# A change to a kernel

A Trainium2 kernel in Tile. Each change is traced through the code before it is run; then its result is given, and at the end why.

## The inputs

From the reference program:

~~~python
D_MODEL = 1024
BATCH = 1
SEQ = 256
DEPTH = 2
GRID_W = 64
CTX_LEN = 256
F32 = jnp.float32
N_EVEN = (DEPTH + 1) // 2
N_ODD = DEPTH // 2
A_HEADS = 4
A_DK = 128
A_DV = 128
A_WIDTH = A_HEADS * A_DK
A_CHUNK = 64
A_IN = 5 * A_WIDTH
B_HEADS = 8
B_KV_HEADS = 2
B_HEAD_DIM = 64
B_QW = B_HEADS * B_HEAD_DIM
B_KVW = B_KV_HEADS * B_HEAD_DIM
B_IN = B_QW + 2 * B_KVW
B_WINDOW = 128
B_BLOCK = 128
ROPE_BASE = 10000.0
EVEN_IN = A_IN + B_IN
EVEN_OUT = A_HEADS * A_DV + B_QW
C_GROUP = 16
C_GROUPS = 32
C_WIDTH = C_GROUP * C_GROUPS
C_STATE = 64
R_HEADS = 8
R_HEAD = 64
R_WIDTH = R_HEADS * R_HEAD
R_LORA_W = 64
R_LORA_A = 64
R_LORA_G = 128
R_SPLITS = (R_WIDTH, R_WIDTH, R_WIDTH, R_LORA_W, R_LORA_W, R_LORA_A, R_LORA_A, R_LORA_G)
R_IN = sum(R_SPLITS)
ODD_IN = C_WIDTH + R_IN
ODD_OUT = C_WIDTH + R_WIDTH
D_FF = 2816
N_EXPERTS = 8
TOP_K = 2
E_FF = 2816
DEEPNORM_ALPHA = (2 * DEPTH) ** 0.25
DEEPNORM_BETA = (8 * DEPTH) ** -0.25
LN_EPS = 1e-5
RWKV_GN_EPS = 64e-5
~~~

The reference program's inputs, by name, type and shape:

~~~text
x: float32 [1, 256, 1024]
c: float32 [1, 1024]
ctx: float32 [1, 256, 1024]
c_ctx: float32 [1024]
ada_w: float32 [2, 1024, 6144]
ada_b: float32 [2, 6144]
ln_g: float32 [2, 2, 1024]
ln_b: float32 [2, 2, 1024]
ev_w_in: float32 [1, 1024, 3328]
ev_w_out: float32 [1, 1024, 1024]
hg_lb: float32 [1, 512]
hg_norm_g: float32 [1, 512]
attn_sink: float32 [1, 8]
ffn_w_gate: float32 [1, 1024, 2816]
ffn_w_up: float32 [1, 1024, 2816]
ffn_w_down: float32 [1, 2816, 1024]
od_w_in: float32 [1, 1024, 2432]
od_w_out: float32 [1, 1024, 1024]
s5_lam_re: float32 [1, 2, 32, 64]
s5_lam_im: float32 [1, 2, 32, 64]
s5_log_dt: float32 [1, 2, 32]
s5_b_re: float32 [1, 32, 64, 16]
s5_b_im: float32 [1, 32, 64, 16]
s5_c_re: float32 [1, 32, 16, 64]
s5_c_im: float32 [1, 32, 16, 64]
s5_d: float32 [1, 512]
s5_glu_w: float32 [1, 512, 512]
rwkv_mu: float32 [1, 1920]
rwkv_w0: float32 [1, 2, 512]
rwkv_w2: float32 [1, 2, 64, 512]
rwkv_a0: float32 [1, 2, 512]
rwkv_a2: float32 [1, 2, 64, 512]
rwkv_g2: float32 [1, 128, 512]
rwkv_k_k: float32 [1, 512]
rwkv_k_a: float32 [1, 512]
rwkv_r_k: float32 [1, 8, 64]
rwkv_ln_g: float32 [1, 512]
rwkv_ln_b: float32 [1, 512]
moe_router_w: float32 [1, 1024, 8]
moe_router_b: float32 [1, 8]
moe_w_gate: float32 [1, 8, 1024, 2816]
moe_w_up: float32 [1, 8, 1024, 2816]
moe_w_down: float32 [1, 8, 2816, 1024]
~~~

## The kernel

This version passes the check below. Parts that the changes do not touch are left out, as marked.

~~~python
from contextlib import ExitStack
import numpy as np
import concourse.bass as bass
import concourse.tile as tile
from concourse import mybir
F32 = mybir.dt.float32
F32R = mybir.dt.float32r
I32 = mybir.dt.int32
U32 = mybir.dt.uint32
AF = mybir.ActivationFunctionType
OP = mybir.AluOpType
AX = mybir.AxisListType
PSUM = bass.MemoryType.PSUM
D = 1024
# ... lines 15 to 19 left out
MRAW = 8
# ... lines 21 to 101 left out
def constants():
# ... lines 103 to 110 left out
    neg[:, 0] = np.where(i[None] <= i[:, None], 0.0, -1e30)
    neg[:, 1] = np.where(i[None] >= i[:, None], 0.0, -1e30)
# ... lines 113 to 120 left out
    inv = (np.float32(10000.0) ** (-np.arange(16, dtype=np.float32) / np.float32(16))).astype(np.float32)
    ang = np.concatenate([(pos // 64).astype(np.float32)[:, None] * inv,
                          (pos % 64).astype(np.float32)[:, None] * inv], -1)
# ... lines 124 to 129 left out
    same = (i[:, None] // 64 == i[None] // 64)
# ... lines 131 to 143 left out
class Build:
# ... lines 145 to 150 left out
        if self.dumps is not None and name in self.a:
            self.nc.sync.dma_start(self.a[name], ap)
    def mm(self, out, lhsT, rhs, start, stop):
        self.nc.tensor.matmul(out, lhsT, rhs, start=start, stop=stop, skip_group_check=True)
# ... lines 155 to 157 left out
    def evac(self, out, in_):
        self.flip ^= 1
        if self.flip:
            self.nc.scalar.copy(out, in_)
        else:
            self.nc.vector.tensor_copy(out, in_)
# ... lines 164 to 174 left out
    def rstd(self, pool, var, n, eps, op=OP.add):
        V = self.nc.vector
        t = pool.tile([128, 4, n], F32, name="nwt", tag=f"nwt{n}", bufs=2)
        v, y, w, s = (t[:, i] for i in range(4))
        V.tensor_scalar(v, var, eps, None, op0=op)
        V.tensor_scalar(s.bitcast(I32), v.bitcast(I32), 1, None, op0=OP.logical_shift_right)
        V.tensor_scalar(y.bitcast(I32), s.bitcast(I32), -1.0, 1597463007.0, op0=OP.mult, op1=OP.add)
        for _ in range(3):
# ... lines 183 to 193 left out
    def gemm(self, out, raw, xh, xl, order=None):
# ... lines 195 to 197 left out
        for n, k in enumerate(order):
# ... lines 199 to 202 left out
    def rows(self, out, raws, act, tiles, first=True, last=True):
        for j, (n, raw) in enumerate(raws):
# ... lines 205 to 211 left out
    def gate_rows(self, pool, m, c, streams=(0, 1), bank=None):
        g = pool.tile([128, len(streams), D], F32, name="gb", tag="gb", bufs=1)
        for i, s in enumerate(streams):
# ... lines 215 to 221 left out
    def add_rows(self, pool, t, h, p, g, alpha=None, bufs=2):
        V = self.nc.vector
        hs = slice(h * 512, h * 512 + 512)
# ... lines 225 to 228 left out
        V.scalar_tensor_tensor(x, x, alpha, z, op0=OP.mult, op1=OP.add)
# ... lines 230 to 234 left out
    def bank(self, use, name=None):
# ... lines 236 to 243 left out
    def psum_mx(self, name=None):
        return self.bank("mx", name)
    def psum_ax(self, name=None):
        return self.bank("ax", name)
    def run(self):
        tc, nc, a = self.tc, self.nc, self.a
        with ExitStack() as es:
            self.es = es
            self.per = es.enter_context(tc.tile_pool(name="per", bufs=1))
# ... lines 253 to 258 left out
            if self.stop == 'rwkv':
                self.open_x()
                self.phase("dense")
                with tc.tile_pool(name="adap", bufs=1) as self.adap:
                    self.ada_bufs = 2
                    for _ in self.early():
# ... lines 265 to 285 left out
        nc, a, per = self.nc, self.a, self.per
# ... lines 287 to 309 left out
    def ada(self, l, chunks):
        nc, a = self.nc, self.a
        for n in chunks:
# ... lines 313 to 323 left out
            self.evac(row, p)
# ... lines 325 to 334 left out
    def ada_sums(self, l, chunks, streams):
        nc, a = self.nc, self.a
        ns = len(streams)
        for n in chunks:
            acc = self.adap.tile([128, ns, 512], F32, name="adas", tag="adar" if ns == 1 else "adas", bufs=1)
            for s in range(4):
                raw = self.adap.tile([128, 2, 512], F32, name="adaw", tag="adaw", bufs=self.ada_bufs)
                nc.sync.dma_start(raw, a["ada_w"][l, n, :, s * 2:s * 2 + 2])
                for k in range(2):
                    for i, st in enumerate(streams):
# ... lines 345 to 353 left out
            for i, st in enumerate(streams):
# ... lines 355 to 358 left out
                nc.vector.reduce_sum(t, q.rearrange("p (b k) -> p b k", k=128), axis=AX.X)
# ... lines 360 to 362 left out
    def new_h(self):
        return [tuple(self.hp.tile([128, 512], F32R, name=f"h{n}", tag=f"h{n}", bufs=KB) for n in "hl") for _ in range(KB)]
    def make_h(self, hs, rawp, tiles, scale, bias, streams=(0, 1), raws=None, bank=None, blocks=range(KB)):
        nc = self.nc
        V = nc.vector
        lo_, hi_ = streams[0] * 256, streams[-1] * 256 + 256
        nt = hi_ - lo_
        for k in blocks:
# ... lines 371 to 375 left out
            for i, s in enumerate(streams):
# ... lines 377 to 391 left out
    def layer0(self):
# ... lines 393 to 404 left out
        for n in range(2):
            for _ in self.ada(0, [[2, 0], [3, 1]][n]):
                pass
            self.make_h(hs, xp, x0, lambda k, s: m[:, 8 + k, s:s + 1], lambda k, s: m[:, k, s:s + 1], bank=self.psum_mx,
# ... lines 409 to 415 left out
        mp = e2.enter_context(tc.tile_pool(name="mp", bufs=4, side="right"))
# ... lines 417 to 429 left out
        def ahead():
            for _ in attn:
                pass
            out.extend([self.psum_mm(), self.psum_mm(), self.psum_ax(), self.psum_ax()])
            for n in (0, 2, 3):
                self.rows(out, [w_out(0, n)], act, range(4), n == 0, False)
        for h in range(4):
            for _ in self.gla_head(mp, h, block, ahead if h == 3 else None):
# ... lines 438 to 443 left out
        for _ in fill:
# ... lines 445 to 449 left out
        g = self.gate_rows(lp, m, 16, bank=self.psum_mx)
        self.rows(out, [w_out(0, 1)], act, range(4), False, True)
# ... lines 452 to 459 left out
        def second(raws, act, g, alpha):
            out = [self.psum_mm() for _ in range(4)]
            ws = [(n, self.split_w(raw, [128, 2, 512])) for n, raw in raws]
            for s in (1, 0):
                for t in (2 * s, 2 * s + 1):
                    self.rows(out, ws, act, [t])
# ... lines 466 to 480 left out
        def mid(f, pg, pu):
            r = fp.tile([128, 512], F32, name="r", tag="r", bufs=2)
            nc.scalar.activation(r, pg, AF.Silu)
# ... lines 484 to 490 left out
        two = [up(f, slice(256, 512)) for f in range(2)]
        for f in range(2):
            up(f, slice(0, 256), *two[f])
# ... lines 494 to 496 left out
        for n, (f0, f1) in enumerate(parts):
            for f in range(f0, f1):
                if f >= 2:
                    mid(f, *up(f, slice(0, 512))[0])
                next(tail, None)
                for _ in range(3):
                    next(fill, None)
            if n == 0:
                for _ in tail:
                    pass
                g = self.gate_rows(lp, m, 40)
            if n == 3:
                for _ in fill:
                    pass
                hs, norm, tail = self.norm(lp, 0, 1, self.mod[1], 0)
            for h in range(2):
# ... lines 513 to 516 left out
                out = [self.psum_mm() for _ in range(4)]
                for j in pairs:
                    self.rows(out, [w_down(h, j)], act.get, range(4), j == f0 // 2, j == f1 // 2 - 1)
# ... lines 520 to 523 left out
        for _ in tail((2, 3)):
# ... lines 525 to 532 left out
    def to_y(self, b, raw, cols=slice(None)):
# ... lines 534 to 566 left out
    def gla_head(self, mp, h, block, ahead=None):
        nc = self.nc
        V = nc.vector
# ... lines 570 to 573 left out
        V.scalar_tensor_tensor(q, q, 1.0, pq, op0=OP.add, op1=OP.mult)
# ... lines 575 to 595 left out
        def scores(kc, qc):
            pa = self.psum_mx()
            for c in range(4):
                cs = slice(c * 128, c * 128 + 128)
# ... lines 600 to 606 left out
        for n in range(7):
# ... lines 608 to 623 left out
            for d in range(2):
                x = mp.tile([128, 256 // m], F32, name=f"gt{d}", tag=f"gt{d}_{n % 2}", bufs=1)
# ... lines 626 to 630 left out
        S = [{}, {}]
        for i in range(3):
            for d in range(2):
                c, nx = seq[d][i], seq[d][i + 1]
                cs = slice(c * 128, c * 128 + 128)
# ... lines 636 to 643 left out
                else:
                    V.scalar_tensor_tensor(s, S[d][c], tt[d][:, c:c + 1], pt[:, 128:256], op0=OP.mult, op1=OP.add)
                S[d][nx] = s
# ... lines 647 to 650 left out
        V.scalar_tensor_tensor(gs, gs, 1.0, p, op0=OP.add, op1=OP.mult)
        po = self.psum_mx()
        for c in range(4):
            cs = slice(c * 128, c * 128 + 128)
            todo = [(att[:, cs], v[:, c])]
            todo += [(qp[d][:, cs], S[d][c]) for d in range(2) if c in S[d]]
            for n, (l, r) in enumerate(todo):
                self.mm(po[:, cs], l, r, n == 0, n == len(todo) - 1)
        o, sq = t2("go", 1), t2("gsq", 1)
        nc.scalar.copy(o, po)
# ... lines 661 to 663 left out
        for c in range(4):
            cs = slice(c * 128, c * 128 + 128)
# ... lines 666 to 669 left out
        for c in range(4):
            cs = slice(c * 128, c * 128 + 128)
# ... lines 672 to 677 left out
    def attention(self, mp, block):
        nc = self.nc
        V = nc.vector
# ... lines 681 to 703 left out
        h2 = lambda g: slice(g * 64, g * 64 + 64)
        for qt in range(4):
            nk = 2 if qt < 2 else 4
            mask = qt >= 2
            qs = slice(qt * 128, qt * 128 + 128)
            for j in range(4):
                ps = [self.psum_ax() for _ in range(2)]
                for g in range(2):
                    self.mm(ps[g][:, :nk * 128], q[j][h2(g), qs], k[h2(g), :nk * 128], True, not mask)
# ... lines 713 to 718 left out
                for g in range(2):
                    V.tensor_reduce(st[:, 0, g:g + 1], ps[g][:, :nk * 128], axis=AX.X, op=OP.max, negate=True)
# ... lines 721 to 733 left out
                for g in range(2):
# ... lines 735 to 738 left out
                    self.evac(et[:, :nk * 128], pt[:, :nk * 128])
                    ets.append(et)
                po = self.psum_ax()
                for c in range(nk):
                    for g in range(2):
                        self.mm(po[h2(g), :128], v[:, c, h2(g)], ets[g][:, c * 128:c * 128 + 128], c == 0, c == nk - 1)
                self.to_y(4 + j, po[:, :128], qs)
# ... lines 746 to 761 left out
        V = nc.vector
# ... lines 763 to 785 left out
        def tail(tiles=range(4)):
# ... lines 787 to 796 left out
    def layer1(self, hs, e1):
# ... lines 798 to 807 left out
        def block(n, lat=False):
            p = self.psum_mm()
            c = slice(256, 512) if lat else slice(0, 512)
# ... lines 811 to 832 left out
        before, inv = {}, {}
        def unit():
            n = len(before)
            u = n // 2, n % 2
            before[u] = self.unit_before(*u, ra, *self.unit_tiles(ra))
# ... lines 838 to 859 left out
        for what in ORDER:
# ... lines 861 to 864 left out
            elif what == "i":
                for u in ((0, 0), (0, 1)):
                    inv[u] = self.unit_inverse(ru, *u)
# ... lines 868 to 874 left out
        units = self.rwkv_units(ra, ru, before, inv, lambda n: room[n - 6] if n < 9 else self.unit_tiles(rL if n < 12 else ra, n < 12))
        for n, _ in enumerate(units):
# ... lines 877 to 883 left out
        for _ in s5:
# ... lines 885 to 898 left out
        mp = em.enter_context(tc.tile_pool(name="moe", bufs=1))
# ... lines 900 to 908 left out
        self.mraw = em.enter_context(tc.tile_pool(name="mraw", bufs=1, side="right"))
# ... lines 910 to 912 left out
        kp = em.enter_context(tc.tile_pool(name="mk", bufs=1, side="right"))
# ... lines 914 to 924 left out
    def out_proj(self, op, m):
        nc, a = self.nc, self.a
        V = nc.vector
        x = self.lnp.tile([128, 2, D], F32, name="x2")
        self.x[1] = x
        for t, pieces in enumerate(self.TILES):
            for rows, t0, t1 in pieces:
                nc.scalar.dma_start(x[rows, t], self.d_lat[t0:t1])
        g = self.gate_rows(self.lnp, m, 16, (1,))
        out = [[self.psum_mm() for _ in range(2)] for _ in range(2)]
# ... lines 935 to 961 left out
    def early(self):
# ... lines 963 to 968 left out
        for n, _ in enumerate(fill()):
# ... lines 970 to 973 left out
        for _ in ops:
# ... lines 975 to 995 left out
        V = self.nc.vector
# ... lines 997 to 1012 left out
    def s5_params(self, sp, prm):
        nc, a = self.nc, self.a
        V = nc.vector
        one = lambda n, shape: sp.tile(shape, F32, name=n, bufs=1)
# ... lines 1017 to 1063 left out
        reduce(k, r, th, np.pi / 2, 7, 18)
        V.tensor_mul(t1, r, r)
        poly(t2, t1, (-1.9515295891e-4, 8.3321608736e-3, -1.6666654611e-1))
        V.scalar_tensor_tensor(t2, t2, 1.0, r, op0=OP.add, op1=OP.mult)
        poly(t3, t1, (2.443315711809948e-5, -1.388731625493765e-3, 4.166664568298827e-2, -0.5))
        V.tensor_scalar(t3, t3, 1.0, None, op0=OP.add)
        V.tensor_scalar(t1, k, -1.5, 0.25, op0=OP.add, op1=OP.mult)
        V.tensor_scalar(t1, t1, M, None, op0=OP.add)
        V.tensor_scalar(t1, t1, M, None, op0=OP.subtract)
        V.scalar_tensor_tensor(k, t1, -4.0, k, op0=OP.mult, op1=OP.add)
        odd, t5 = x, r
        V.tensor_scalar(odd, k, 1.0, None, op0=OP.is_equal)
        V.tensor_scalar(t5, k, 3.0, None, op0=OP.is_equal)
# ... lines 1077 to 1096 left out
        for n in (1, 2, 4):
            b = lambda ri: pw[:, ri, :, n:n + 1].to_broadcast([128, 32, n])
            self.cmul(sp, pw[:, 0, :, n + 1:2 * n + 1], pw[:, 1, :, n + 1:2 * n + 1], pw[:, 0, :, 1:n + 1], pw[:, 1, :, 1:n + 1],
                      b(0), b(1), [128, 32, n], f"pw{n}_")
# ... lines 1101 to 1134 left out
        for e in range(0, 8, 2):
            cs = slice(e * 4, e * 4 + 8)
# ... lines 1137 to 1150 left out
    def s5_ops(self, sp):
        nc, a = self.nc, self.a
        V = nc.vector
# ... lines 1154 to 1161 left out
        for e in range(8):
            to, half = self.s5_dram[e // 2], e % 2
            ps = slice(e * 2, e * 2 + 2)
# ... lines 1165 to 1186 left out
            pk = self.psum_mx()
            for n, (d, ri) in enumerate(((1, 0), (1, 1), (0, 0), (0, 1))):
                o, k0 = (112, 0) if d == 0 else (0, 1)
                for i in range(4):
                    pr, g = divmod(i, 2)
                    r = slice(g * 64, g * 64 + 64)
# ... lines 1193 to 1207 left out
    def s5(self, sp, yp):
        nc, a, tc = self.nc, self.a, self.tc
        V = nc.vector
        m4 = lambda n, shape: sp.tile(shape, F32, name=n, tag="m4", bufs=2)
        gl = []
        for e in range(8):
# ... lines 1214 to 1228 left out
            pv = self.psum_tp().rearrange("p (a d r c) -> p a d r c", a=2, d=2, r=2)
            for a_ in range(2):
                for d in range(2):
                    for ri in range(2):
                        for g in range(2):
# ... lines 1234 to 1236 left out
                            self.mm(pv[g * 64:g * 64 + 64, a_, d, ri], wb[:, a_, d, ri, g * 64:g * 64 + 64], rhs, True, True)
            ev = lambda ri: E[:, ri].rearrange("p (a d) c -> p a d c", d=2)
            t1, t2, t3, t4 = self.cmul(sp, None, None, ev(0), ev(1), pv[:, :, :, 0], pv[:, :, :, 1], [128, 2, 2, 64], "rt_")
# ... lines 1240 to 1248 left out
            for d in range(2):
                rv = (lambda ap: ap[:, :, ::-1]) if d else (lambda ap: ap)
                for g in range(2):
                    r = slice(g * 64, g * 64 + 64)
# ... lines 1253 to 1306 left out
        V = self.nc.vector
        yh, yl = (y[:, b] for y in self.s_y)
        two = lambda x: x.rearrange("p (a b) -> p a b", b=64)
# ... lines 1310 to 1312 left out
    def rwkv_in(self, e1, rA, rB, block):
        nc, a, tc = self.nc, self.a, self.tc
        V = nc.vector
        rp = e1.enter_context(tc.tile_pool(name="rin", bufs=1))
# ... lines 1317 to 1323 left out
        self.r_tw, self.r_ta, self.r_tg = (rB.tile([128, n], F32, name=f"rt{n_}", tag=f"rt{n_}", bufs=1) for n_, n in enumerate((T, T, 256)))
# ... lines 1325 to 1334 left out
        def prep(n):
# ... lines 1336 to 1340 left out
            ss = slice(1, 2) if lat else slice(0, 2)
# ... lines 1342 to 1354 left out
    def rwkv_prep(self, rA, rp, prep):
        nc, a = self.nc, self.a
        V = nc.vector
        one = lambda n, shape, p=rp: p.tile(shape, F32, name=n, bufs=1)
# ... lines 1359 to 1372 left out
        for n, t in enumerate((self.r_tw, self.r_ta)):
            for d in range(2):
                r1, r2 = slice(d * 64, d * 64 + 64), slice(64 - d * 64, 128 - d * 64)
# ... lines 1376 to 1378 left out
        def lora(d, i):
# ... lines 1380 to 1385 left out
            rows = slice(d * 64, d * 64 + 64)
            ps = []
            for n in range(2):
                p = self.psum_mm()
                self.mm(p, wh[:, n], tt[:, n, d], True, False)
                self.mm(p, wl[rows, n], tt[rows, n, d], False, True)
# ... lines 1392 to 1420 left out
        def keys(i):
# ... lines 1422 to 1424 left out
            p = self.psum_mx()
# ... lines 1426 to 1428 left out
            p = self.psum_mx()
# ... lines 1430 to 1433 left out
        def products(i, kk, parts):
            for d, (aa, ex, en) in enumerate(parts):
                X = rp.tile([128, 8, 4, 64], F32, name="rX", tag="rX", bufs=2)
# ... lines 1437 to 1439 left out
                V.tensor_mul(X[:, :, 0], ch(t), ch(en))
                V.scalar_tensor_tensor(X[:, :, 2, 1:], kko[:, :, 1:], -0.5, ch(ex)[:, :, :63], op0=OP.mult, op1=OP.mult)
                V.tensor_scalar(X[:, :, 2, 0:1], kko[:, :, 0:1], -0.5, None, op0=OP.mult)
                pg = self.psum_mx().rearrange("p (c t) -> p c t", t=64)
                for c in range(8):
                    for h in range(2):
                        hr = slice(h * 64, h * 64 + 64)
                        self.mm(pg[hr, c], X[hr, c, 0], X[hr, c, 2], True, True)
                G = t2("rG", [128, 8, 64], 1)
                V.tensor_mul(G, pg, tri[:, 0, None, :].to_broadcast([128, 8, 64]))
# ... lines 1450 to 1452 left out
                V.tensor_mul(X[:, :, 1], ch(aa), ch(en))
                nc.scalar.copy(X[:, 4:, 3], od(ex, d)[:, 4:])
                V.tensor_copy(self.r_last[:, d, :, i:i + 1], ch(ex)[:, :, 63:64])
                dx = self.d_x[d][:, :, i].rearrange("c p x -> p c x")
                nc.sync.dma_start(dx[:, :4, :192], X[:, :4, :3].rearrange("p c s t -> p c (s t)"))
                nc.sync.dma_start(dx[:, 4:], X[:, 4:].rearrange("p c s t -> p c (s t)"))
# ... lines 1459 to 1468 left out
    def rwkv_values(self, rB):
# ... lines 1470 to 1473 left out
        for t in range(4):
# ... lines 1475 to 1477 left out
            for d, x in enumerate((vt, rev)):
                pt = self.psum_mx()
# ... lines 1480 to 1484 left out
    TILES = [[(slice(0, 128), 64, 192)], [(slice(0, 64), 0, 64), (slice(64, 128), 192, 256)]]
    PLACE = {5: (0, slice(0, 64)), 6: (0, slice(64, 128)), 4: (1, slice(0, 64)), 7: (1, slice(64, 128))}
    def rwkv_gates(self, rV, rB):
        nc, a = self.nc, self.a
        V = nc.vector
# ... lines 1490 to 1497 left out
        for n, pieces in enumerate(self.TILES):
            pg, pb = self.psum_mm(), self.psum_mx()
            f, c = self.r_f[:, n], self.r_c[:, n]
            for rows, t0, t1 in pieces:
                nc.sync.dma_start(c[rows], self.d_v[0][256 + t0:256 + t1])
                self.mm(pg[rows], self.r_tg[:, t0:t1], g2, True, True)
                for i in range(4):
                    self.mm(pb[rows, i * 2:i * 2 + 2], k[:, i, 256 + t0:256 + t1], bd[:, ::64], True, True)
            b = rV.tile([128, 8], F32, name="rbt", tag="rbt", bufs=2)
            nc.scalar.copy(f, pg)
            nc.scalar.copy(b, pb[:, :8])
            hv = lambda x: x.rearrange("p (h v) -> p h v", v=64)
            V.tensor_mul(hv(c), hv(c), b[:, :, None].to_broadcast([128, 8, 64]))
            nc.gpsimd.tensor_add(c, c, ln[1])
            nc.gpsimd.tensor_mul(c, c, f)
            nc.gpsimd.tensor_mul(f, f, ln[0])
    def rwkv_inverse(self, es):
        nc = self.nc
        V = nc.vector
        rp = es.enter_context(self.tc.tile_pool(name="rinv", bufs=1, side="right"))
        M = rp.tile([128, 64, 64], F32, name="rM", bufs=1)
        flat = lambda t: t.rearrange("d c i (h s) t -> (d c i h) (s t)", h=2)
        Mf = M.rearrange("p s t -> p (s t)")
        nc.sync.dma_start(Mf, flat(self.d_g))
        V.memset(Mf[:, ::65], 1.0)
        self.d_w = self.dram.tile([2, 8, 4, 128, 32], F32, name="drw")
        dw = self.d_w.rearrange("d c i (h s) t -> (d c i h) s t", h=2)
        W = rp.tile([128, 32, 32], F32, name="rW", tag="rW", bufs=1)
        nc.scalar.copy(W, M[:, 0:32, 32:64].rearrange("p s t -> p t s"))
        nc.gpsimd.dma_start(dw[:, 32:64], W)
        P = rp.tile([128, 512], F32, name="rP", bufs=1)
        for m in (2, 4, 8, 16):
            nb = 32 // m
            step = 2 * m * 65
            def view(s0, t0, ns, nt):
                full = Mf[:, s0 * 64 + t0:]
                ap = full[:, 0:1]
                return bass.AP(tensor=ap.tensor, offset=ap.offset, ap=[ap.ap[0], [step, nb], [64, ns], [1, nt]])
            Pv = P[:, :nb * m * m].rearrange("p (b s t) -> p b s t", s=m, t=m)
            def tmp():
                t = rp.tile([128, 512], F32, name="rt", tag="rt", bufs=3)
                return t[:, :nb * m * m].rearrange("p (b s t) -> p b s t", s=m, t=m)
            bc = lambda ap, s, u: ap.to_broadcast([128, nb, s, u])
            V.tensor_copy(Pv, view(0, m, m, m))
            for r in range(m - 1):
                w = m - 1 - r
                tv = tmp()
                V.tensor_mul(tv[:, :, :, :w], bc(view(0, m + r, m, 1), m, w), bc(view(m + r, m + r + 1, 1, w), m, w))
                V.tensor_add(Pv[:, :, :, r + 1:], Pv[:, :, :, r + 1:], tv[:, :, :, :w])
            o = view(0, m, m, m)
            V.tensor_copy(o, Pv)
            for r in range(1, m):
                tv = tmp()
                V.tensor_mul(tv[:, :, :r], bc(view(0, r, r, 1), r, m), bc(Pv[:, :, r:r + 1], r, m))
                ov = view(0, m, r, m)
                V.tensor_add(ov, ov, tv[:, :, :r])
        self.d_y = self.dram.tile([2, 8, 4, 128, 64], F32, name="dry")
        nc.scalar.dma_start(flat(self.d_y), Mf)
        W = rp.tile([128, 32, 32], F32, name="rW", tag="rW", bufs=1)
        nc.scalar.copy(W, M[:, 0:32, 0:32].rearrange("p s t -> p t s"))
        nc.scalar.dma_start(dw[:, 0:32], W)
    SEQ = [[0, 1, 2, 3, 4, 5, 6, 7], [3, 2, 1, 0, 7, 6, 5, 4]]
    def unit_tiles(self, pool, apart=False):
        lk = pool.tile([128, 2, 4, 64], F32, name="lk", tag="lk", bufs=3 if apart else 6)
        zh = pool.tile([128, 4, 128], F32, name="zh", tag="zh", bufs=3 if apart else 6)
        return lk, zh
    def unit_before(self, i, d, rp, lk, zh, zp=None):
        nc = self.nc
        V = nc.vector
        tri = self.tri
        h2 = lambda h: slice(h * 64, h * 64 + 64)
        hi = h2(1)
        p128 = lambda n: self.psum_mx(n).rearrange("p (a b) -> p a b", a=4)
        ch = self.SEQ[d][i]
        lat = ch >= 4
        X = rp.tile([128, 4, 256], F32, name="uX", tag="uX", bufs=2)
        n = 256 if lat else 192
        nc.sync.dma_start(X[:, :, :n], self.d_x[d][ch][:, :, :n])
        if i:
            for h in range(2):
                nc.sync.dma_start(lk[h2(h), h], self.d_x[d][ch][h2(h), :, 128:192])
        bc = lambda ap: ap[:, None, :].to_broadcast([ap.shape[0], 4, 64])
        z = R = None
        if lat:
            t0 = (ch - 4) * 64
            r = self.r_r[:, :, t0:t0 + 64]
            R = zp.tile([128, 4, 64], F32, name="uRr", tag="uRr", bufs=6)
# ... lines 1585 to 1594 stand in the diff
            pg = p128(f"gram{d}{i}")[:, :, :64]
            for p in range(4):
                for h in range(2):
                    self.mm(pg[h2(1 - h), p], X[h2(h), p, 64:128], X[h2(h), p, 128:192], True, True)
            for h in range(2):
                V.tensor_mul(lk[h2(1 - h), h], pg[h2(1 - h)], bc(tri[h2(1 - h), 0]))
        if i < 7:
            dl = rp.tile([128, 4, 128], F32, name="udl", tag="udl", bufs=1)
            dec = self.r_last[:, d, ch]
            nc.gpsimd.tensor_mul(dl, self.ident[:, None, :].to_broadcast([128, 4, 128]),
                                 dec[:, :, None].to_broadcast([128, 4, 128]))
            pt = p128(f"ztr{d}{i}")
            for p in range(4):
                self.mm(pt[:, p], X[:, p, 0:128], dl[:, p], True, True)
            nc.scalar.copy(zh, pt)
        return lk, z, zh, R
    def unit_inverse(self, rp, i, d):
        nc = self.nc
        ch = self.SEQ[d][i]
        Y = rp.tile([128, 4, 64], F32, name="uY", tag="uY", bufs=4)
        W = rp.tile([128, 4, 32], F32, name="uW", tag="uW", bufs=2)
        nc.scalar.dma_start(W, self.d_w[d, ch].rearrange("i p t -> p i t"))
# ... lines 1617 to 1632 stand in the diff
        V = nc.vector
        O = self.r_O = rp.tile([128, 2, 512], F32, name="rO", bufs=1)
        h2 = lambda h: slice(h * 64, h * 64 + 64)
        lo, hi = h2(0), h2(1)
        p64 = lambda n: self.psum_mm(n)[:, :256].rearrange("p (a b) -> p a b", b=64)
        heads = [(p, h) for p in range(4) for h in range(2)]
        new_state = lambda: rp.tile([128, 2, 4, 64], F32, name="uT", tag="uT", bufs=6)
        state = [new_state() for _ in range(2)]
        todo = [(i, d) for i in range(8) for d in range(2)]
        before = dict(done)
        def ahead(n0, n1):
# ... lines 1644 to 1662 stand in the diff
            vus, Rs, Ss = [], [], list(state)
            for d in range(2):
                ch, S = self.SEQ[d][i], state[d]
                vu = rp.tile([128, 4, 2, 64], F32, name="vu", tag="vu", bufs=4)
                dv = self.d_v[d][ch * 64:ch * 64 + 64].rearrange("t (p h v) -> t p h v", p=4, h=2)
                nc.sync.dma_start(vu[hi], dv)
                for h in range(2):
                    nc.sync.dma_start(S[h2(1 - h), h], dv[:, :, h])
                vus.append(vu)
            for d in range(2):
                lk, S = before[i, d][0], state[d]
                pq = p64(f"pq{d}{i}")
                for p, h in heads:
                    r = slice(0, 128) if i else h2(1 - h)
                    self.mm(pq[h2(h), p], lk[r, h, p], S[r, h, p], True, True)
                R = rp.tile([128, 4, 64], F32, name="uR", tag="uR", bufs=2)
                nc.scalar.copy(R, pq)
# ... lines 1680 to 1688 stand in the diff
                    zh, S, dec = before[i, d][2], state[d], self.r_last[:, d, self.SEQ[d][i]]
                    ph = p64(f"ph{d}{i}")
                    N = new_state()
                    t = None
                    if i:
# ... lines 1694 to 1702 stand in the diff
                            (V.tensor_copy if h else nc.scalar.copy)(N[h2(h), h], ph[h2(h)])
                    state[d] = N
                for d in range(2):
                    inv[i + 1, d] = self.unit_inverse(rp, i + 1, d)
            if left:
                outputs(*left)
            left = (i, Ss, vus) if lat else None
            if i < 3:
                ahead(2 * i + 6, 2 * i + 8)
            if i in (4, 5):
                ahead(2 * i + 4, 2 * i + 6)
            yield
        outputs(*left)
    def rwkv_finish(self, rp, yp, n):
        nc = self.nc
        V = nc.vector
        o = self.r_O[:, n].rearrange("p (h v) -> p h v", v=64)
        st = rp.tile([128, 8, 6], F32, name="ost", tag="ost", bufs=1)
        mv = rp.tile([128, 8, 2], F32, name="omv", tag="omv", bufs=1)
        for h in range(8):
            V.bn_stats(st[:, h], o[:, h])
            V.bn_aggr(mv[:, h], st[:, h])
        b8 = lambda x: x[:, :, None].to_broadcast([128, 8, 64])
        nc.gpsimd.tensor_sub(o, o, b8(mv[:, :, 0]))
        nc.gpsimd.tensor_mul(self.r_O[:, n], self.r_O[:, n], self.r_f[:, n])
        rs = self.rstd(rp, mv[:, :, 1], 8, 64e-5)
        V.tensor_mul(o, o, b8(rs))
        o = self.r_O[:, n]
        V.tensor_add(o, o, self.r_c[:, n])
        pt = self.psum_mx()
        for i in range(4):
            self.tr(pt[:, i * 128:i * 128 + 128], o[:, i * 128:i * 128 + 128])
        pt = pt.rearrange("p (i t) -> p i t", t=128)
        yh, yl = (y[:, :, n * 128:n * 128 + 128] for y in self.r_y)
        nc.scalar.copy(yh, pt)
        V.tensor_sub(yl, pt, yh.bitcast(F32))
    def route_consts(self, mp, op, m):
        nc, a = self.nc, self.a
        V = nc.vector
        one = lambda n, shape, dt=F32: mp.tile(shape, dt, name=n, bufs=1)
        self.rw = op.tile([128, KB, NE], F32, name="rw")
        nc.gpsimd.dma_start(self.rw, a["moe_router_w"])
        self.rb = op.tile([128, NE], F32, name="rbias")
        nc.gpsimd.dma_start(self.rb, a["moe_router_b"].to_broadcast([128, NE]))
        self.io8 = op.tile([128, NE], F32, name="io8")
        nc.gpsimd.iota(self.io8, pattern=[[1, NE]], base=0, channel_multiplier=0, allow_small_or_imprecise_dtypes=True)
        self.slots = one("slots", [128, 2, 128])
        nc.gpsimd.iota(self.slots, pattern=[[1, 256]], base=1000, channel_multiplier=0, allow_small_or_imprecise_dtypes=True)
        self.gate, self.place = (one(n, [128, 2, NE]) for n in ("gate", "place"))
        self.count = one("count", [1, 2, NE], I32)
        sc = self.sc = op.tile([128, 2, KB], F32, name="sc")
        g, b = (self.lncol[:, 1, 0, n] for n in range(2))
        V.tensor_mul(sc[:, 0], g, m[:, 32:40, 1])
        V.tensor_mul(sc[:, 1], b, m[:, 32:40, 1])
        V.tensor_add(sc[:, 1], sc[:, 1], m[:, 24:32, 1])
    def moe_route(self, mp, op, kp, m, out):
        nc, a = self.nc, self.a
        V = nc.vector
        before = kp.tile([128, 128], F32, name="before")
        nc.gpsimd.dma_start(before, a["c_before"])
        one = kp.tile([128, 1], F32, name="one")
        nc.gpsimd.memset(one, 1.0)
        on = one.to_broadcast([128, 128])
        sel = op.tile([128, 2, NE], F32, name="sel")
        w = op.tile([128, 2, 4, NE], F32, name="rtmp")
        ix = op.tile([128, 2, NE], U32, name="rix")
        raws = []
        next(out)
        def norm(t):
            x = self.x[1][:, t]
            st = op.tile([128, 2, 6], F32, name="st", tag="st", bufs=2)
            mv = op.tile([128, 2], F32, name="mv", tag="mv", bufs=2)
            for h in range(2):
                V.bn_stats(st[:, h], x[:, h * 512:h * 512 + 512])
            V.bn_aggr(mv, st)
            rs = self.rstd(op, mv[:, 1:2], 1, 1e-5)
            nb = op.tile([128, 1], F32, name="nb", tag="nb", bufs=2)
            V.scalar_tensor_tensor(nb, mv[:, 0:1], -1.0, rs, op0=OP.mult, op1=OP.mult)
            nc.scalar.activation(x[:, 512:], x[:, 512:], AF.Identity, bias=nb, scale=rs)
            V.tensor_scalar(x[:, :512], x[:, :512], mv[:, 0:1], rs, op0=OP.subtract, op1=OP.mult)
            raw = op.tile([128, KB, 128], F32, name="hraw", tag="wo", bufs=3)
            for h in range(2):
# ... lines 1785 to 1788 left out
                for k in range(4):
                    kk = h * 4 + k
                    ks = slice(k * 128, k * 128 + 128)
# ... lines 1792 to 1796 left out
        def router(t):
# ... lines 1798 to 1812 left out
            self.mm(pr[:, 0:NE], before, sel[:, t], t == 0, True)
            pl = self.place[:, t]
            V.scalar_tensor_tensor(pl, pr[:, 0:NE], 1000.0, sel[:, t], op0=OP.add, op1=OP.mult)
        def by_rows(t):
            raw = raws[t]
            th, tl = (kp.tile([128, D], F32R, name=f"ht{n}{t}") for n in "hl")
            for h in range(2):
                hs = slice(h * 512, h * 512 + 512)
# ... lines 1821 to 1832 left out
        def later():
# ... lines 1834 to 1847 left out
            V.tensor_reduce(cf[:, 1, 0:1], cf[:, 0], axis=AX.X, op=OP.max)
# ... lines 1849 to 1873 left out
    def expert_gather(self, e, base):
        nc, mp = self.nc, self.gp
        V = nc.vector
# ... lines 1877 to 1879 left out
        if base:
            rows = self.mraw.tile([128, 2048], F32, name="mraw", tag="mraw", bufs=MRAW)
        else:
            rows = mp.tile([128, D], F32, name="gr", tag="gr", bufs=1)
        for h in range(2):
            hs = slice(h * 512, h * 512 + 512)
# ... lines 1886 to 1888 left out
            self.evac(rows[:, hs], pt)
        hg = [self.yp.tile([128, KB, 128], F32R, name=f"hg{n}", tag=f"y{n}", bufs=2) for n in "hl"]
        for h in range(2):
            pt = self.psum_tp()
            for k in range(4):
                self.tr(pt[:, k * 128:k * 128 + 128], rows[:, (h * 4 + k) * 128:(h * 4 + k) * 128 + 128])
# ... lines 1895 to 1913 left out
    def expert(self, e, hg, back, ahead=(), todo=None, between=None):
        nc, mp = self.nc, self.mw
        V = nc.vector
# ... lines 1917 to 1938 left out
        dn = [self.psum_mx() for _ in range(2)]
# ... lines 1940 to 1950 left out
        before = None
        for c in range(6):
            width = 512 if c < 5 else 256
            n = c * 4
            pg = proj(n, width)
# ... lines 1956 to 1959 left out
            nc.scalar.activation(x[:, :width], pg[:, :width], AF.Silu)
# ... lines 1961 to 1970 left out
            if before is not None:
                down(*before)
            before = (c, (ah, al))
        down(*before)
# ... lines 1975 to 1996 left out
        V = nc.vector
# ... lines 1998 to 2028 left out
    def norm_out(self, t, gb, o):
        nc = self.nc
        V = nc.vector
# ... lines 2032 to 2041 left out
        for h in range(2):
            hs = slice(h * 512, h * 512 + 512)
# ... lines 2044 to 2071 left out
~~~

## The check

Each version is built for the chip and then run in the instruction-level simulator with its race detector on. The run must end, and the outputs must be finite and agree with the reference within bounds. A version can fail by a data race, a semaphore race, a deadlock, NaN or inf, wrong values, a read of memory that it has not written, or a refusal by the build. The simulator fills memory that was never written with NaN and refuses most reads of bytes that still belong to an earlier tile. Tile gives a tile its slot at its first write; tiles of one tag take their slots in the order in which the code first writes them, while other ready work may be reordered; a deadlock over slots is found when the kernel is built. The race detector takes semaphore waits and drains, with what follows from them, as order. Queue order serves between TensorE's matmuls and transposes, except in the row-tile case below; on another engine it does not order a compute instruction's write after an earlier compute instruction's read, whatever the distance. It also counts as data races, when nothing orders them, two engines on one PSUM bank and 32-partition quadrant, reads included; two matmuls from different row tiles of one tiling mode into one bank and quadrant; and two Pool instructions in which different Q7 cores both read or both write the same 16 partitions, the cores being counted from each operand's start partition. A wait on an engine's compute instruction covers its earlier compute instructions. Most reads of SBUF or PSUM bytes last written under another tensor's name are refused, padding included.

## Change 1, to the kernel above

~~~diff
--- before.py
+++ after.py
@@ -1585,10 +1585,11 @@
             nc.gpsimd.tensor_mul(R, X[:, :, 192:256], r)
             nc.gpsimd.tensor_copy(X[:, :, 192:256], R)
             z = zp.tile([128, 4, 2, 64], F32, name="uz", tag="uz", bufs=6)
-            for h in range(2):
-                pg = p128(f"gram{d}{i}")
-                for p in range(4):
-                    self.mm(pg[:, p], X[h2(h), p, 0:128], X[h2(h), p, 128:256], True, True)
+            pgs = [p128(f"gram{d}{i}") for _ in range(2)]
+            for p in range(4):
+                for h in range(2):
+                    self.mm(pgs[h][:, p], X[h2(h), p, 0:128], X[h2(h), p, 128:256], True, True)
+            for h, pg in enumerate(pgs):
                 V.tensor_mul(lk[h2(1 - h), h], pg[hi, :, 0:64], bc(tri[hi, 0]))
                 V.tensor_mul(z[:, :, h], pg[:, :, 64:128], bc(tri[:, 1 + d]))
         else:
@@ -1617,16 +1618,17 @@
         nc.scalar.dma_start(Y, self.d_y[d, ch].rearrange("i p t -> p i t"))
         pi = self.psum_mx(f"pi{d}{i}")[:, :256].rearrange("p (n a b) -> p n a b", n=2, a=4)
         pb = rp.tile([128, 4, 32], F32, name="uP", tag="uP", bufs=2)
+        r, o = ([slice(h * 64 + s, h * 64 + s + 32) for h in range(2)] for s in (32, 0))
+        for p in range(4):
+            for h in range(2):
+                self.mm(pi[o[h], 0, p], W[r[h], p], Y[r[h], p, 32:64], True, True)
         for h in range(2):
-            r, o = slice(h * 64 + 32, h * 64 + 64), slice(h * 64, h * 64 + 32)
-            for p in range(4):
-                self.mm(pi[o, 0, p], W[r, p], Y[r, p, 32:64], True, True)
-            self.evac(pb[o], pi[o, 0])
+            self.evac(pb[o[h]], pi[o[h], 0])
+        for p in range(4):
+            for h in range(2):
+                self.mm(pi[o[h], 1, p], W[o[h], p], pb[o[h], p], True, True)
         for h in range(2):
-            o = slice(h * 64, h * 64 + 32)
-            for p in range(4):
-                self.mm(pi[o, 1, p], W[o, p], pb[o, p], True, True)
-            self.evac(Y[o, :, 32:64], pi[o, 1])
+            self.evac(Y[o[h], :, 32:64], pi[o[h], 1])
         return Y
     def rwkv_units(self, ra, rp, done, inv, room):
         nc = self.nc
@@ -1644,19 +1646,20 @@
             for n in range(n0, n1):
                 before[todo[n]] = self.unit_before(*todo[n], ra, *room(n), rp)
         def outputs(i, Ss, vus):
-            for d in range(2):
-                n, rows = self.PLACE[self.SEQ[d][i]]
-                z, X, S, vu = before[i, d][1], before[i, d][3], Ss[d], vus[d]
-                for h in range(2):
-                    po = self.psum_mx(f"po{d}{i}")[:, :256].rearrange("p (a b) -> p a b", b=64)
-                    for p in range(4):
-                        self.mm(po[rows, p], z[:, p, h], vu[:, p, h], True, False)
-                        self.mm(po[rows, p], X[h2(h), p], S[h2(h), h, p], False, True)
-                    o = O[rows, n].rearrange("p (a h v) -> p a h v", a=4, h=2)[:, :, h]
-                    if (d == 0) == (self.SEQ[d][i] < 6):
-                        nc.scalar.copy(o, po[rows])
-                    else:
-                        V.tensor_add(o, o, po[rows])
+            po = self.psum_mx(f"po{i}")
+            pv = po.rearrange("p (a h v) -> p a h v", a=4, h=2)
+            where = [self.PLACE[self.SEQ[d][i]] for d in range(2)]
+            n = where[0][0]
+            assert where[1][0] == n
+            for k in range(2):
+                for p, h in heads:
+                    for d, (_, rows) in enumerate(where):
+                        l, r = ((before[i, d][1][:, p, h], vus[d][:, p, h]), (before[i, d][3][h2(h), p], Ss[d][h2(h), h, p]))[k]
+                        self.mm(pv[rows, p, h], l, r, k == 0 and p == 0 and h == 0, k == 1)
+            if i < 6:
+                nc.scalar.copy(O[:, n], po)
+            else:
+                V.tensor_add(O[:, n], O[:, n], po)
         left = None
         for i in range(8):
             last, lat = i == 7, i >= 4
@@ -1680,9 +1683,9 @@
                 Rs.append(R)
             for d in range(2):
                 pz = p64(f"pz{d}{i}")
+                for p, h in heads:
+                    self.mm(pz[h2(h), p], inv[i, d][h2(h), p], Rs[d][h2(h), p], True, True)
                 for h in range(2):
-                    for p in range(4):
-                        self.mm(pz[h2(h), p], inv[i, d][h2(h), p], Rs[d][h2(h), p], True, True)
                     (V.tensor_copy if h else nc.scalar.copy)(vus[d][lo, :, h], pz[h2(h)])
             if not last:
                 for d in range(2):
@@ -1694,9 +1697,9 @@
                         t = rp.tile([128, 4, 64], F32, name="ulT", tag="ulT", bufs=2)
                         for h in range(2):
                             nc.gpsimd.tensor_mul(t[h2(h)], S[h2(h), h], dec[h2(h), :, None].to_broadcast([64, 4, 64]))
+                    for p, h in heads:
+                        self.mm(ph[h2(h), p], zh[:, p, h2(h)], vus[d][:, p, h], True, True)
                     for h in range(2):
-                        for p in range(4):
-                            self.mm(ph[h2(h), p], zh[:, p, h2(h)], vus[d][:, p, h], True, True)
                         if i:
                             V.tensor_add(N[h2(h), h], t[h2(h)], ph[h2(h)])
                         else:
~~~

### Trace

1. The hunks, in order.
- Hunk 1, `unit_before`, latent branch: both `gram` PSUM tiles (`pgs`, use "mx") are taken first, the matmuls interleave `h` inside `p`, and the `tensor_mul` reads into `lk` and `z` follow.
- Hunk 2, `unit_inverse`: matmuls into the single tile `pi` interleave `h` inside `p`. The `evac` calls into `pb` and `Y` move behind all eight matmuls of a stage.
- Hunk 3, `outputs`: four `po` tiles become one `[128, 512]` tile viewed as `pv`, looped `k`, `p`, `h`, `d`. `start` is set only at `k == 0 and p == 0 and h == 0`. One copy or add covers all of `O[:, n]`.
- Hunk 4: the `pz` matmuls run over `heads` before the copies into `vus[d]`.
- Hunk 5: the `ph` matmuls run over `heads` before the adds or copies into `N`.

2. The rule for TensorE pairs. The Trainium skill, "TensorE: Matmul & The Clock Gate", states that a matmul's row tile follows the start partition of `lhsT`/`rhs` and its column tile follows the start partition of the output. The check counts two matmuls from different row tiles of one tiling mode into one bank and quadrant as a race. Queue order does not cover that pair. Each hunk is therefore listed by row tile, mode and output quadrant.

3. Hunk 1. Do `h=0` and `h=1` meet in one bank? `X[h2(0), p, 0:128]` is row tile 0 and `X[h2(1), ...]` is row tile 64, both K=64, M=128, writing all four quadrants. They go to `pgs[0]` and `pgs[1]`, two live tiles of 4×128 fp32 = 2 KiB each, so two banks. Two "mx" tiles are now live together. The body of `bank` is left out, so its slot count is not shown. The printed `dn = [self.psum_mx() for _ in range(2)]` holds two at once, so at least two slots exist. All columns read are written under the same name before the reads.

4. Hunk 2, tiles. `r = [32:64, 96:128]` and `o = [0:32, 64:96]`. Stage 0, K=M=32: `h=0` runs row tile 32 into quadrant 0, `h=1` runs row tile 96 into quadrant 2. Stage 1: `h=0` runs row tile 0 into quadrant 0, `h=1` row tile 64 into quadrant 2. Inside a stage the two row tiles write different quadrants.

5. Hunk 2, across stages. Quadrant 0 is written by row tile 32 and then by row tile 0. Are they ordered? Stage 1 reads `pb[o[h], p]`, written by `self.evac(pb[o[h]], pi[o[h], 0])`, which waits on the stage 0 matmuls. That semaphore chain closes it, for quadrant 2 as well. Every matmul has `start=True, stop=True`, so the cleared bits lose no partial sum. The two evacs alternate ScalarE and VectorE on quadrants 0 and 2. `Y[o[h], :, 32:64]` is written on partitions 0:32 and 64:96, while stage 0 read `Y[r[h]]` on 32:64 and 96:128.

6. Hunk 3, indices. `outputs` runs for `i` = 4 to 7.
- i=4: chunks 4 and 7, `PLACE` gives (1, 0:64) and (1, 64:128).
- i=5: chunks 5 and 6, (0, 0:64) and (0, 64:128).
- i=6: chunks 6 and 5, (0, 64:128) and (0, 0:64).
- i=7: chunks 7 and 4, (1, 64:128) and (1, 0:64).
The assert holds on all four trips. Is copy against add preserved? The old test `(d == 0) == (SEQ[d][i] < 6)` is true for i=4 (chunk 4 with d=0, chunk 7 with d=1) and i=5, and false for i=6 and i=7. This equals `i < 6`, so `O[:, 1]` and `O[:, 0]` are copied whole before they are added to. The view `(a h v)` of `pv` matches the old view of `O`.

7. Hunk 3, written-bits. The Trainium skill, "PSUM — Partial Sum Buffer", states that a first matmul clears the bits of the whole bank on the quadrants it writes, and that later groups in disjoint columns then overwrite. At `k=0, p=0, h=0`, d=0 clears quadrants 0-1 and d=1 clears quadrants 2-3 (swapped for i=6, 7). Neither clears the other's quadrants. The remaining `k=0` matmuls write new 64-column blocks with clear bits and overwrite. The `k=1` matmuls find the bits set and add. All 128×512 elements are written before `nc.scalar.copy(O[:, n], po)`. The values would be right in program order.

8. Hunk 3, row tiles. At `k=0`, `z[:, p, h]` and `vu[:, p, h]` span 128 partitions, K=128, M=64, one row tile. At `k=1` the operands are `before[i, d][3][h2(h), p]` and `Ss[d][h2(h), h, p]`, K=64, M=64. The sequence for i=4, p=0:
- h=0, d=0: row tile 0, into `pv[0:64, 0, 0]`, quadrants 0-1.
- h=0, d=1: row tile 0, into `pv[64:128, 0, 0]`, quadrants 2-3.
- h=1, d=0: row tile 64, into `pv[0:64, 0, 1]`, quadrants 0-1.
- h=1, d=1: row tile 64, into `pv[64:128, 0, 1]`, quadrants 2-3.
The first and third share the bank of `po` and quadrants 0-1, in the same 64×64 mode, from row tiles 0 and 64. The alternation repeats through p=3 and on every trip to i=7.

9. Does anything order the first and third? No evacuation stands between them; the only reader of `po` follows the whole loop. The third's inputs, `R` from `unit_before` and `S[h2(1), 1]`, were produced before this call and do not depend on the first matmul. Tile gives two TensorE instructions on one tile queue order only. The same PSUM page states that different row tiles must be synchronised by software and that disjoint columns of one bank and quadrant still collide. The old code took a fresh `po` per `h`, so each tile saw one 64-row tile. The merged tile removes that separation, which leaves a PSUM bank conflict.

10. Hunk 4. `inv[i, d][h2(h), p]` gives row tile 0 into `pz[0:64]` and row tile 64 into `pz[64:128]`: different quadrants. The ScalarE copy reads quadrants 0-1 and the VectorE copy reads 2-3, both after matmuls Tile makes them wait on. They write disjoint `vus[d][lo, :, h]` columns.

11. Hunk 5. `zh[:, p, h2(h)]` and `vus[d][:, p, h]` span 128 partitions, so one row tile writes both halves of `ph`. Both `lo` halves of `vu` are written in hunk 4, earlier in the trip. Each matmul is its own group.

12. Weighing. Hunks 2, 4 and 5 close on distinct quadrants or semaphore chains. Hunk 1 closes on two banks, with a slot deadlock only a remote possibility given the unseen `bank`. Hunk 3 changes no shape or flag that the hardware rules forbid, and `skip_group_check=True` is passed by `mm`. The unordered row-tile pair of steps 8 and 9 exists on every schedule, first at `outputs(4, ...)`. The forecast is a data race reported there.

Verdict before the run: it fails with a data race (chance of passing: 7 in 100).

### Result

The version failed with a data race.

~~~text
PsumBankConflict: PSUM bank conflict (core 0): PE WRITE(po4_11142) and the earlier PE WRITE(po4_11142) both use PSUM bank 5, partitions 0-31, and nothing orders them: the earlier instruction is PE instruction #5185 and engine PE is only synchronized with PE instructions through #5143. PSUM collision: two Tensor Engine matmuls from different row tiles (stationary operands at SBUF partitions 0 and 64, tiling mode 64x64) write the same PSUM bank quadrant (partitions 0-63 and 0-63) without ordering. The PE array runs different row tiles of one tiling mode concurrently; on trn2 this is NRT error 1004 (PSUM_COLLISION) at 4 or more fp32 columns per matmul and silently wrong sums at 1-2 columns.
Prior Instruction I-11159 :  PE Matmult out=[dt.float32@po4_11142_set:[[512, 64], [1, 64]]] in=[dt.float32@uT_10563_set:[[512, 64], [1, 64]], dt.float32@uRr_10088_set:[[256, 64], [1, 64]]] start_tensor_calc=False stop_tensor_calc=True tile_size=(64, 64) tile_position=(0, 0) 
Current Instruction I-11161 :  PE Matmult out=[dt.float32@po4_11142_set+64:[[512, 64], [1, 64]]] in=[dt.float32@uT_10563_set+33024:[[512, 64], [1, 64]], dt.float32@uRr_10088_set+16384:[[256, 64], [1, 64]]] start_tensor_calc=False stop_tensor_calc=True tile_size=(64, 64) tile_position=(64, 0) 
~~~

## Trying a fix

Steps 8 and 9 found this: `po4_11142`, bank 5, takes the 64x64 matmuls I-11159 from row tile 0 and I-11161 from row tile 64 on partitions 0-63. A repair can separate `h`; a bank per `h` keeps the interleaving.

~~~diff
--- before.py
+++ after.py
@@ -1647,6 +1647,5 @@
                 before[todo[n]] = self.unit_before(*todo[n], ra, *room(n), rp)
         def outputs(i, Ss, vus):
-            po = self.psum_mx(f"po{i}")
-            pv = po.rearrange("p (a h v) -> p a h v", a=4, h=2)
+            po = [self.psum_mx(f"po{i}")[:, :256].rearrange("p (a b) -> p a b", b=64) for _ in range(2)]
             where = [self.PLACE[self.SEQ[d][i]] for d in range(2)]
             n = where[0][0]
@@ -1656,9 +1655,11 @@
                     for d, (_, rows) in enumerate(where):
                         l, r = ((before[i, d][1][:, p, h], vus[d][:, p, h]), (before[i, d][3][h2(h), p], Ss[d][h2(h), h, p]))[k]
-                        self.mm(pv[rows, p, h], l, r, k == 0 and p == 0 and h == 0, k == 1)
-            if i < 6:
-                nc.scalar.copy(O[:, n], po)
-            else:
-                V.tensor_add(O[:, n], O[:, n], po)
+                        self.mm(po[h][rows, p], l, r, k == 0 and p == 0, k == 1)
+            for h in range(2):
+                o = O[:, n].rearrange("p (a h v) -> p a h v", a=4, h=2)[:, :, h]
+                if i < 6:
+                    nc.scalar.copy(o, po[h])
+                else:
+                    V.tensor_add(o, o, po[h])
         left = None
         for i in range(8):
~~~

Each `po[h]` now receives 64-row matmuls from one row tile only, and `d` still selects different quadrants. The start at `p == 0` clears each bank once per half before any sum is kept. Two "mx" tiles live together, as the `gram` pair in `unit_before` already does. The remaining risk is a later fault that the first message hid, in the outputs of i=5 to 7; it looks small. Chance of passing: 91 in 100.

The patched version passed the check.

The pass confirms that a bank per `h` removes the reported pair and that the `p == 0` starts give right outputs; it was not run on a chip, and no run tested hunks 1, 2, 4 and 5 alone. The patch cures the fault and keeps the `k`, `p`, `h`, `d` interleaving. It gives up the single tile and the single copy or add over `O[:, n]`. That two "mx" tiles can be live together rests on the body of `bank`, which is left out; the build and the pass bear it out here.

## Why change 1 failed

The rule is the one in the message and in the Trainium skill, "PSUM — Partial Sum Buffer": different row tiles of one tiling mode may not use one bank and quadrant at once, and software must order them.

A chip would meet this fault: each matmul writes 64 fp32 columns, and that page gives error 1004 from 4 columns up (not run).

The trace in hindsight. Steps 8 and 9 decided it and hold: the run reported the pair that they list. Step 3 rested on the left-out body of `bank` and inferred two "mx" slots from `dn`; the failing version was built and ran as far as `outputs`, so no slot deadlock arose. The patched version changes `outputs` alone and passes, so hunks 1, 2, 4 and 5 pass the check as part of it. Step 7's claim about values in the merged tile was not run to an output.

To carry over. When PSUM tiles are merged or matmul loops interleaved, list for each matmul the operand start partition, tile mode, bank and output quadrants. Two row tiles of one mode writing one bank and quadrant need separate live tiles, or a wait or an explicit drain between them, even at disjoint columns.
